# A change to a kernel

A Trainium2 kernel in raw Bass. Each change is traced through the code before it is run; then its result is given, and at the end why.

## The inputs

From the reference program:

~~~python
D_MODEL = 2048
BATCH = 1
SEQ = 256
DEPTH = 1
POOL_WIDTH = D_MODEL // 2
POOL_WINDOWS = (2, 4, 8, 16)
POOL_GROUPS = len(POOL_WINDOWS)
POOL_GROUP_DIM = POOL_WIDTH // POOL_GROUPS
SB_HEAD_DIM = 128
SB_HEADS = (D_MODEL // 2) // SB_HEAD_DIM
SB_WIDTH = SB_HEADS * SB_HEAD_DIM
N_BRANCHES = 2
IN_WIDTH = POOL_WIDTH + 3 * SB_WIDTH + N_BRANCHES * D_MODEL
D_FF = 4 * D_MODEL
Q_BLOCK = 128
N_MOD = 6
EPS = 1e-6
ATTN_WIDTH = D_MODEL // 2
ATTN_HEAD_DIM = 128
ATTN_HEADS = ATTN_WIDTH // ATTN_HEAD_DIM
DILATED_BRANCHES = ((128, 1), (512, 4), (2048, 16))
ROPE_THETA = 500000.0
ROPE_DIM = ATTN_HEAD_DIM // 4
HG_WIDTH = D_MODEL - ATTN_WIDTH
HG_EXPAND = 128
HG_HEADS = HG_WIDTH // HG_EXPAND
HG_CHUNK = 64
MIX_WIDTH = ATTN_WIDTH + HG_WIDTH
IN_COLS = 3 * ATTN_WIDTH + 4 * HG_WIDTH
D_FF_2 = 4 * D_MODEL
_drawn_inputs = setup_inputs
def setup_inputs(seed=0):
    out = dict(first_inputs(seed))
    for name, value in second_inputs(seed + 1).items():
        if name != "x":
            out[name + "_2"] = value
    return out
def setup_inputs(seed=0):
    import zlib
    import numpy as np
    out = dict(_drawn_inputs(seed))
    spreads = {}
    factors = {'norm1_w': 5.295,
     'q_norm_w': 8.0,
     'k_norm_w': 8.0,
     'pool_scale': 3.775,
     'norm1_w_2': 4.807,
     'q_norm_w_2': 8.0,
     'k_norm_w_2': 8.0,
     'attn_out_norm_w_2': 36.458,
     'hg_lb_logits_2': 8.0,
     'hg_norm_w_2': 8.0,
     'norm2_w_2': 11.031,
     'norm2_w': 3.852}
    for name, (base, spread) in spreads.items():
        noise = np.random.default_rng([zlib.crc32(name.encode()), seed]).standard_normal(out[name].shape)
        drawn = base * np.exp(spread * noise) if base else spread * noise
        out[name] = __import__('jax').numpy.asarray(drawn.astype(out[name].dtype))
    for name, factor in factors.items():
        out[name] = (out[name] * factor).astype(out[name].dtype)
    return out
~~~

## The kernel

This version passes the check below. Parts that the changes do not touch are left out, as marked.

~~~python
from contextlib import ExitStack
import numpy as np
import concourse.bass as bass
from concourse import mybir
F32 = mybir.dt.float32
F32R = mybir.dt.float32r
I32 = mybir.dt.int32
ALU = mybir.AluOpType
ACT = mybir.ActivationFunctionType
AX = mybir.AxisListType.X
D = 2048
S = 256
KT = D // 128
EPS = 1e-6
# ... lines 15 to 22 left out
class Op:
    def __init__(self, eng, sem=None, value=0):
        self.eng, self.sem, self.value, self.used = eng, sem, value, False
class Queues:
# ... lines 27 to 30 left out
    def put(self, eng, fn, waits):
        op = Op(eng, self.sems[eng])
        for w in waits:
            w.used = True
        self.q[eng].append((waits, fn, op))
        return op
    def pe(self, fn, *waits):
        return self.put("pe", fn, waits)
    def act(self, fn, *waits):
        return self.put("act", fn, waits)
    def dve(self, fn, *waits):
        return self.put("dve", fn, waits)
    def pool(self, fn, *waits):
        return self.put("pool", fn, waits)
    def dma(self, eng, sem, out, in_, *waits):
        n = self.counts[id(sem)] = self.counts.get(id(sem), 0) + 16
        op = Op("dma", sem, n)
        for w in waits:
            w.used = True
        self.q[eng].append((waits, lambda e: e.dma_start(out, in_), op))
# ... lines 51 to 58 left out
    def play(self, name, e):
        seen = {}
        for waits, fn, op in self.q[name]:
            need = {}
            for w in waits:
# ... lines 64 to 76 left out
def constants():
    i = np.arange(128)
    s, t = i[:, None], i[None, :]
    sq = {
# ... lines 81 to 91 left out
    for w in (2, 4, 8, 16):
        src, dst = p[:, None], p[None, :]
# ... lines 94 to 119 left out
def two_pi_parts(scale):
    import math
    left = [math.pi * 2 * scale]
    parts = []
    rest = 2 * math.pi
    for bits in (9, 9, 9):
# ... lines 126 to 128 left out
        parts.append(v * scale)
        rest -= v
    parts.append(float(np.float32(rest)) * scale)
    return parts
def program(nc, I, C, out):
    ctx = ExitStack()
    with ctx:
        Q = Queues(nc, ctx)
        pe, act, dve, pool = Q.pe, Q.act, Q.dve, Q.pool
        def sb(name, shape, dt=F32, stack=ctx):
            return stack.enter_context(nc.sbuf_tensor(name, shape, dt))
        def sem(name):
            return ctx.enter_context(nc.semaphore(name))
        PS = ctx.enter_context(nc.psum_tensor("PS", [128, 8, 512], F32))
        RAW = sb("RAW", [128, NR, 1024])
        WH = sb("WH", [128, NH, 1024], F32R)
        WL = sb("WL", [128, NH, 1024], F32R)
        AH = sb("AH", [128, KT, S], F32R)
        AL = sb("AL", [128, KT, S], F32R)
        X = sb("X", [128, 2, D])
        ACC = sb("ACC", [128, D])
        G = sb("G", [128, D])
        SQ = sb("SQ", [128, 2 * 128])
        VC = sb("VC", [128, 112])
# ... lines 153 to 162 stand in the diff
        misc = {}
        def load(name, dst, src, *waits):
            if name not in misc:
                misc[name] = sem("s_" + name)
            return Q.dma("pool", misc[name], dst, src, *waits)
        def mm(o, l, r, start, stop, *waits):
            return pe(lambda e: e.matmul(o, l, r, start=start, stop=stop, skip_group_check=True), *waits)
        def tr(o, i, *waits):
            return pe(lambda e: e.transpose(o, i, ident), *waits)
        def tt(o, a, b, op, *waits):
            return dve(lambda e: e.tensor_tensor(o, a, b, op), *waits)
        def ts(o, a, s1, s2, op0, op1, *waits):
            if s2 is None:
                return dve(lambda e: e.tensor_scalar(o, a, s1, None, op0), *waits)
            return dve(lambda e: e.tensor_scalar(o, a, s1, s2, op0, op1), *waits)
        def stt(o, a, s, b, op0, op1, *waits):
            return dve(lambda e: e.scalar_tensor_tensor(out=o, in0=a, scalar=s, in1=b, op0=op0, op1=op1), *waits)
        def af(o, i, f, *waits, **kw):
            return act(lambda e: e.activation(o, i, f, **kw), *waits)
        def red(o, i, op, *waits):
            return dve(lambda e: e.tensor_reduce(o, i, AX, op), *waits)
        f32 = lambda ap: ap.bitcast(F32)
        plan = []
        def plan_w(name, w, k0, nk, n0):
            for k in range(k0, k0 + nk, 2):
                src = w[k * 128:(k + 2) * 128, n0:n0 + 512].rearrange("(t p) n -> p t n", p=128)
                plan.append(("w", name, src))
        def ada_chunks(w, g, blk):
            v = w.rearrange("(p t) n -> p t n", t=16)
            return [("a", (blk, g, t, h), v[:, t, g * D + h * 1024:g * D + (h + 1) * 1024])
                    for t in range(16) for h in range(2)]
        def spread(part, groups, a, b):
            todo = [c for g in groups for c in g + [None] * 6][:-6]
            n, mixed, done = b - a, list(part[:a]), 0
            for i, item in enumerate(part[a:b]):
                mixed.append(item)
                while done * n < (i + 1) * len(todo):
                    if todo[done] is not None:
                        mixed.append(todo[done])
                    done += 1
            return mixed + list(part[b:])
# ... lines 204 to 218 left out
        ada1 = [ada_chunks(I["w_ada"][0], g, 0) for g in range(6)]
        ada2 = [ada_chunks(I["w_ada_2"][0], g, 1) for g in range(6)]
        seg_in1(range(0, 16))
        for n in range(4):
            plan_w("aup", I["w_a_up"][0], 0, 8, n * 512)
        for n in range(4):
            plan_w("bup", I["w_b_up"][0], 0, 8, n * 512)
        for n in range(4):
            plan_w("wo", I["w_o"][0], 0, 16, n * 512)
        head_plan, plan = plan, []
# ... lines 229 to 232 left out
        for n in range(4):
            plan_w("out2", I["w_out_2"][0], 8, 8, n * 512)
        for n in range(4):
            plan_w("out2", I["w_out_2"][0], 0, 8, n * 512)
        in2_plan, plan = plan, []
# ... lines 238 to 244 stand in the diff
        raw_rel = [[] for _ in range(NR)]
        w_rel = [[] for _ in range(NH)]
        state = {"emit": 0, "w": 0, "got": 0}
# ... lines 248 to 254 left out
        def emit_next():
            j = state["emit"]
            state["emit"] += 1
            kind, info, src = plan[j]
            slot = j % NR
            flat = RAW[:, slot, :]
            if kind == "w":
                d = Q.dma("sp", raw_sem[slot], flat.rearrange("p (t n) -> p t n", t=2), src, *raw_rel[slot])
                b = state["w"] % NH
                state["w"] += 1
                hi = af(WH[:, b, :], flat, ACT.Copy, d, *w_rel[b])
                lo = tt(WL[:, b, :], flat, f32(WH[:, b, :]), ALU.subtract, hi, d, *w_rel[b])
                raw_rel[slot] = [hi, lo]
                conv.append((info, b, hi, lo))
                return True
            d = Q.dma("sp", raw_sem[slot], flat, src, *raw_rel[slot])
# ... lines 271 to 341 left out
        for name, n in rows:
            src = I[name][0].rearrange("(r c) -> r c", c=128)
# ... lines 344 to 350 left out
        def vc(name, t=0):
            return VC[:, vcol[name] + t:vcol[name] + t + 1]
# ... lines 353 to 364 left out
        def load_gate(blk, g):
            src = I["b_ada" if blk == 0 else "b_ada_2"][0:1, g * D:(g + 1) * D].partition_broadcast(128)
# ... lines 367 to 380 left out
        def finish_ada(blk, g, ops):
# ... lines 382 to 389 left out
            dst = 4 * blk + {0: 1, 1: 0, 3: 3, 4: 2}[g]
# ... lines 391 to 412 left out
        def linear(name, nk, hi, lo, ready, evac, k0=0, late=False):
            b = 2 * (pair[0] % 2)
            pair[0] += 1
            for k in range(0, nk, 2):
                _, s, h, l = get(name)
                for kk in range(2):
                    kt = k0 + k + kk
                    wh = WH[:, s, kk * 512:(kk + 1) * 512]
                    wl = WL[:, s, kk * 512:(kk + 1) * 512]
                    for t in range(2):
                        o = PS[:, b + t, :]
                        first, last = k + kk == 0, k + kk == nk - 1
                        ah, al = hi[:, kt, t * 128:(t + 1) * 128], lo[:, kt, t * 128:(t + 1) * 128]
                        w = [h, l, *ready[kt]] + (bank_rel[b + t] if first else [])
                        mm(o, ah, wh, first, False, *w)
                        mm(o, ah, wl, False, False)
                        m = mm(o, al, wh, False, last)
                w_rel[s] = [m]
                if k + 2 < nk:
                    after_chunk()
            finish_block(b, evac, m, late)
        def linear_t(name, hi, lo, ready, evac):
            b = 2 * (pair[0] % 2)
            pair[0] += 1
            for k in range(0, KT, 2):
                _, s, h, l = get(name)
                for kk in range(2):
                    kt = k + kk
                    first, last = kt == 0, kt == KT - 1
                    for j in range(4):
# ... lines 443 to 445 left out
                        w = [h, l, *ready[kt]] + (bank_rel[b + j // 2] if first else [])
                        mm(o, wh, hi[:, kt, :], first and j % 2 == 0, False, *w)
                        mm(o, wh, lo[:, kt, :], False, False)
                        m = mm(o, wl, hi[:, kt, :], False, last)
                w_rel[s] = [m]
# ... lines 451 to 470 stand in the diff
                    cols = slice(n * 512, (n + 1) * 512)
                    sc = SS[:, 10 + t:11 + t]
                    if t == 0:
                        ops[t, n] = ts(xn[:, t, cols], X[:, t, cols], sc, None, ALU.mult, None, r)
                    else:
                        ops[t, n] = af(xn[:, t, cols], X[:, t, cols], ACT.Copy, r, scale=sc)
            return ops
        def normed_t(mod, hi, lo, xn, h, x_ops, dst_rel, ready):
# ... lines 479 to 484 stand in the diff
                    o = PS[:, bk, (k % 2) * 256:(k % 2) * 256 + 256]
                    for t in range(2):
                        w = bank_rel[bk] if k % 2 == 0 and t == 0 else []
                        m = tr(o[:, t * 128:(t + 1) * 128], xn[:, t, k * 128:(k + 1) * 128], xs[t, k // 4], lq, *w)
                vs = []
                for k in (k2, k2 + 1):
                    o = PS[:, bk, (k % 2) * 256:(k % 2) * 256 + 256]
                    vs.append(ts(h[:, k % 4, :], o, a_col[:, k:k + 1], b_col[:, k:k + 1], ALU.mult, ALU.add,
# ... lines 493 to 503 stand in the diff
            try:
                next(gen)
                side.append(gen)
# ... lines 507 to 513 left out
        def split_from_psum(ps, hi, lo, scale, *waits):
            if scale is None:
                c = af(hi, ps, ACT.Copy, *waits)
                l = tt(lo, ps, f32(hi), ALU.subtract, c)
            else:
                c = af(hi, ps, ACT.Copy, *waits, scale=scale)
                l = stt(lo, ps, scale, f32(hi), ALU.mult, ALU.subtract, c)
# ... lines 521 to 525 left out
        def squares(dump, t, n, *waits):
            return af(dump, X[:, t, n * 512:(n + 1) * 512], ACT.Square, *waits, accum_out=SS[:, 4 * t + n:4 * t + n + 1])
        def squares_later(ops, rel, dump, t, n, x):
            def emit():
                ops[t, n] = squares(dump, t, n, x)
                rel[t] = [ops[t, n]]
# ... lines 532 to 538 left out
        def ff(name, hi, lo, ready, fa, fb, store):
# ... lines 540 to 545 left out
            f_ready = [None] * 16
            f_rel = [[], []]
            rel = [[], []]
# ... lines 549 to 551 left out
            def first(r):
                half = r % 2
                for cb in range(2):
                    def evac(j, ps, m, cb=cb):
                        base = 8 * half + 4 * cb + 2 * j
                        a = af(rl[:, j, :], ps, ACT.Relu, m, *rel[j])
                        hh = fa[:, base:base + 2, :].rearrange("p a b -> p (a b)")
                        ll = fb[:, base:base + 2, :].rearrange("p a b -> p (a b)")
                        c = af(hh, rl[:, j, :], ACT.Square, a, *f_rel[half])
                        s = af(fs[:, j, :], rl[:, j, :], ACT.Square, a, *rel[j])
                        l = tt(ll, fs[:, j, :], f32(hh), ALU.subtract, s, c, *f_rel[half])
                        rel[j] = [l, c]
                        f_ready[base] = f_ready[base + 1] = [c, l]
                        return [a]
                    linear_t(name + "1", hi, lo, ready, evac)
            def second(r):
                half = r % 2
                for n in range(4):
                    cols = slice(n * 512, (n + 1) * 512)
                    def evac(t, ps, m, n=n, cols=cols):
                        f_rel[half] = [m]
                        a = acc[:, t, cols]
                        if r == 0:
                            acc_op[t, n] = af(a, ps, ACT.Copy, m)
                            return [acc_op[t, n]]
                        v = tt(a, ps, a, ALU.add, m, acc_op[t, n])
                        acc_op[t, n] = v
                        if r < 7:
                            return [v]
                        p = tt(tmp[:, t, :], a, G[:, cols], ALU.mult, v, *g_now, *trel[t])
                        x = tt(X[:, t, cols], X[:, t, cols], tmp[:, t, :], ALU.add, p)
                        trel[t] = [x]
                        xout[t, n] = x
                        if not store:
                            squares_later(xout, trel, tmp[:, t, :], t, n, x)
                        if store:
                            Q.dma("pool", s_out, out[0, t * 128:(t + 1) * 128, cols], X[:, t, cols], x)
# ... lines 589 to 595 stand in the diff
                    first(r + 1)
                second(r)
            g_rel = [xout[t, n] for t in range(2) for n in range(4)]
            st.close()
            return [[xout[t, n] for n in range(4)] for t in range(2)]
        def plain_t(src, ops, hi, lo, ks, ready, dst_rel, scale=None, per=1):
            for k in ks:
                bk = 4 + k % 4
                for t in range(2):
                    w = bank_rel[bk] if t == 0 else []
                    m = tr(PS[:, bk, t * 128:(t + 1) * 128], src(t, k), *ops(t, k), *w)
                r = split_from_psum(PS[:, bk, 0:256], hi[:, k, :], lo[:, k, :],
                                    None if scale is None else scale(k), m, *dst_rel)
                bank_rel[bk] = r
                ready[k] = r
                if (k + 1) % per == 0:
                    yield
        phase.close()
        at_ = ExitStack()
        BH = sb("BH", [128, KT, S], F32R, at_)
        BL = sb("BL", [128, KT, S], F32R, at_)
        UQ = sb("UQ", [128, 4, 2, 1024], F32, at_)
        SG = sb("SG", [128, 2, D], F32, at_)
        TMP = sb("TMP", [128, 2, 512], F32, at_)
        ST = sb("ST", [128, 512], F32, at_)
# ... lines 621 to 627 stand in the diff
            bk = 4 + (k2 // 2) % 3
            for k in (k2, k2 + 1):
                for t in range(2):
                    m = tr(PS[:, bk, (k % 2) * 256 + t * 128:(k % 2) * 256 + t * 128 + 128],
                           xn[:, t, k * 128:(k + 1) * 128], xs[t], lq, *(bank_rel[bk] if k == k2 and t == 0 else []))
            c = af(xT[:, k2:k2 + 2, :].rearrange("p a s -> p (a s)"), PS[:, bk, :], ACT.Copy, m)
            bank_rel[bk] = [c]
# ... lines 635 to 640 left out
        a_ready, vs = [], []
        for k in range(KT + 2):
            if k < KT:
                v = ts(xT[:, k, :], xT[:, k, :], a_col[:, k:k + 1], b_col[:, k:k + 1], ALU.mult, ALU.add,
                       xt_ops[k // 2], *mods)
                vs.append((v, af(AH[:, k, :], xT[:, k, :], ACT.Copy, v)))
            if k >= 2:
                v, c = vs[k - 2]
                l = tt(AL[:, k - 2, :], xT[:, k - 2, :], f32(AH[:, k - 2, :]), ALU.subtract, c)
                a_ready.append([c, l])
        last_norm = [a_ready[-1][1], *a_ready[-2]]
        PM = SG[:, 0, 0:1536]
# ... lines 653 to 662 left out
        def proj1(n):
            which, half = n // 2, n % 2
            def evac(t, ps, m):
                dst = UQ[:, which, t, half * 512:(half + 1) * 512]
                a = af(dst, ps, ACT.Copy, m, *last_norm, *(pool_done if which == 3 else []))
                u_ops[which, t, half] = a
                if which not in (1, 2):
                    return [a]
                s = af(TMP[:, t, :], ps, ACT.Square, m, *last_norm, *tmp_rel[t])
                r = red(MS[:, which - 1, t, half * 4:half * 4 + 4], heads(TMP[:, t, :]), ALU.add, s)
                tmp_rel[t] = [r]
                q_ms[which, t, half] = r
                return [s]
            linear("in1", 16, AH, AL, a_ready, evac, late=True)
        b_ready = [None] * 16
        def pooling():
            for g in range(4):
                for c in range(2):
                    o = PS[:, 4, c * 256:c * 256 + 256]
                    m0, m1 = PM[:, g * 384:g * 384 + 256], PM[:, g * 384 + 256:g * 384 + 384]
# ... lines 683 to 723 left out
        QKT = UQ[:, 0, 0, :].rearrange("p (b x) -> p b x", b=2)
# ... lines 725 to 728 left out
        def stick(h):
            b = h % 2
            qk, e1, e2, e3 = QKT[:, b, :], E1[:, b, :], E2[:, b, :], E3[:, b, :]
            T, Z, E, O = PS[:, 4, :], PS[:, 5, :], PS[:, 6, :], PS[:, 7, :]
# ... lines 733 to 769 left out
            b_ready[8 + h] = split_from_psum(O[:, 0:256], BH[:, 8 + h, :], BL[:, 8 + h, :], None, m)
            bank_rel[7] = b_ready[8 + h]
# ... lines 772 to 783 left out
                    except StopIteration:
                        gens.remove(g)
                yield
# ... lines 787 to 837 stand in the diff
        b1 = ExitStack()
        BH = sb("BH1", [128, KT, S], F32R, b1)
        BL = sb("BL1", [128, KT, S], F32R, b1)
        pn = ExitStack()
        h2 = [None] * KT
        xn = sb("xn1", [128, 2, D], F32, pn)
        hn = sb("hn1", [128, 4, 256], F32, pn)
        start(normed_t(1, BH, BL, xn, hn, [[xw[t, n] for n in range(4)] for t in range(2)], [a_last[0], *b_last, *m_ready[15]], h2))
        x_ops = ff("ff", BH, BL, h2, AH, AL, False)
# ... lines 847 to 861 left out
        POS = sb("POS", [128, 2], I32, b2)
# ... lines 863 to 872 left out
        a_ready = [None] * KT
# ... lines 874 to 899 left out
        def in2(n):
            if n < 6:
                which, half = n // 2, n % 2
                def evac(t, ps, m):
                    a = af(QK[:, which, t, half * 512:(half + 1) * 512], ps, ACT.Copy, m, *f_used)
                    ak_op[which, t, half] = a
                    return [a]
                return linear("in2", 16, AH, AL, a_ready, evac, late=True)
            which, half = {3: 0, 4: 1, 5: 2, 6: 3}[n // 2], n % 2
            cols = slice(half * 512, (half + 1) * 512)
            def evac(t, ps, m):
                dst = planes[which][:, t, cols]
                a_last[:] = [m]
                if which == 2:
                    hg_op[2, t, half] = af(dst, ps, ACT.Copy, m, *a_ready[15])
                    return [hg_op[2, t, half]]
                if which in (0, 3):
                    s = af(dst, ps, ACT.Sigmoid, m, *a_ready[15])
                    o = stt(dst, ps, HD ** -0.5 if which == 0 else 1.0, dst, ALU.mult, ALU.mult, s)
                    hg_op[which, t, half] = o
                    return [o]
                s = af(TS[:, t, :], ps, ACT.Sigmoid, m, *ts_rel[t])
                a = tt(TS[:, t, :], TS[:, t, :], LB[:, 1, cols], ALU.mult, s, *lb_op)
                b = tt(TS[:, t, :], TS[:, t, :], LB[:, 0, cols], ALU.add, a)
                hg_op[1, t, half] = ts(dst, TS[:, t, :], -1.0, 1.0, ALU.mult, ALU.add, b, *f_done)
                c = ts(TS[:, t, :], TS[:, t, :], 2.0 ** -64, None, ALU.max, None, b, hg_op[1, t, half])
                def log_f():
                    yield
                    yield
                    o = af(HK[:, 1, t, cols], TS[:, t, :], ACT.Ln, c, *a_ready[15])
                    hg_op[4, t, half] = o
# ... lines 931 to 937 stand in the diff
        lv3 = lambda ap: ap.rearrange("p (l s) -> p l s", s=128)
        last_t = []
        def hgrn(i):
# ... lines 941 to 953 left out
            e0 = af(EX[:, 0:512], PS[:, 4, :], ACT.Exp, m, *rel["EX"])
            e1 = af(EX[:, 512:1024], PS[:, 5, :], ACT.Exp, m2)
            c = af(XT[:, :], X7[:, 0:256], ACT.Copy, m3, *rel["XT"])
# ... lines 957 to 960 left out
                loaded.append(load("cn", CN, C["cn"], *last_t))
            yield
            nq, nk = 8 if t == 1 else 7, 7
# ... lines 964 to 975 stand in the diff
                for l in range(4 * part, 4 * part + 4):
                    o = PS[:, 6, (l % 4) * 128:(l % 4) * 128 + 128]
                    if l == 0:
# ... lines 979 to 983 left out
                v = tt(MP[:, d], PS[:, 6, :], CL[:, d], ALU.mult, m, l_cl, *rel["MP"])
# ... lines 985 to 987 left out
                p[part] = tt(MP[:, q], MP[:, q], MP[:, q2], ALU.add, v)
                if part == 0:
                    rel["XT"] = [m]
                    yield
            rel["KP"] = rel["QP"] = [m]
            if t == 1:
                m = mm(X7[:, 256:384], K7, QP[:, 896:1024], True, True, *rel["K7w"], *bank_rel[7])
                ca = af(A2[:, 128:256], X7[:, 256:384], ACT.Copy, m, *rel["A1"])
                bank_rel[7] = [ca]
                rel["K7"] = rel["QP"] = [m]
            v = tt(MP[:, 0:256], MP[:, 0:256], MP[:, 512:768], ALU.add, *p)
            v = tt(A2[:, 0:128], MP[:, 0:128], MP[:, 128:256], ALU.add, v, *rel["A0"])
            rel["MP"] = [v]
            yield
            yield
            O = X7[:, 384:512]
            m = mm(O, A2[:, 0:128], HG[:, 1, t, hs], True, t == 0, v, hg_op[2, t, hh], *bank_rel[7])
            rel["A0"] = [m]
# ... lines 1006 to 1008 left out
            o_op[t, h] = af(HG[:, 0, t, hs], O, ACT.Copy, m)
            bank_rel[7] = [o_op[t, h]]
        MS2 = SM[:, 8:40].rearrange("p (a t h) -> p a t h", a=2, t=2)
        RS2 = SM[:, 40:72].rearrange("p (a t h) -> p a t h", a=2, t=2)
        OS = SM[:, 72:88].rearrange("p (t h) -> p t h", t=2)
        OR = SM[:, 88:104].rearrange("p (t h) -> p t h", t=2)
# ... lines 1015 to 1021 left out
        loaded, trig, wb_loaded, hg_end, in2_end = [], [], [], [], []
        mix_hl = []
        mix_h, mix_a = [None] * 8, [None] * 8
        def gate_mix():
# ... lines 1026 to 1028 left out
            hg_end.extend([o_op[t, h] for t in range(2) for h in range(8)])
            hk.close()
            mix_hl.extend([sb("MHI", [128, 8, S], F32R, b2), sb("MLO", [128, 8, S], F32R, b2)])
            for half in range(2):
                cols = slice(half * 512, (half + 1) * 512)
                hh = slice(half * 4, half * 4 + 4)
                for t in range(2):
                    d = MP[:, 512 * t:512 * t + 512]
                    o = HG[:, 0, t, cols]
                    s = af(d, o, ACT.Square, *hg_end, *rel["MP"])
                    s = red(OS[:, t, hh], heads(d), ALU.add, s)
# ... lines 1040 to 1045 stand in the diff
                while (3, 1, half) not in hg_op:
                    yield
                cols = slice(half * 512, (half + 1) * 512)
                for t in range(2):
                    o = HG[:, 0, t, cols]
                    hs_rdy[t, half] = tt(o, o, HG[:, 2, t, cols], ALU.mult, q[t, half], hg_op[3, t, half])
                yield
                yield from plain_t(lambda t, k: HG[:, 0, t, k * 128:(k + 1) * 128], lambda t, k: [hs_rdy[t, k // 4]],
                                   *mix_hl, range(4 * half, 4 * half + 4), mix_h, hg_end, lambda k: vc("hg_norm_w_2"), 2)
        def angles():
            l_cf = load("cf", CF, C["freq"], *f_done)
            wb_loaded.append(load("wbq", WB[:, 0, :], I["q_norm_w_2"][0:1, :].partition_broadcast(128), *f_done))
            wb_loaded.append(load("wbk", WB[:, 1, :], I["k_norm_w_2"][0:1, :].partition_broadcast(128), *f_done))
            for _ in range(3):
                yield
            pf = SM[:, 104:106]
            v = dve(lambda e: e.tensor_copy(pf, POS[:, :]), l_pos)
            for t in range(2):
                o = ts(ang[:, t * 16:(t + 1) * 16], CF, pf[:, t:t + 1], None, ALU.mult, None, v, l_cf, *f_done)
            yield
            for scale in (2.0 ** 24, 2.0 ** 12, 1.0):
                magic = 12582912.0
                o = ts(kk, ang, float(1.0 / (2 * np.pi * scale)), magic, ALU.mult, ALU.add, o)
                o = ts(kk, kk, -magic, None, ALU.add, None, o)
                for part in two_pi_parts(scale):
                    o = stt(ang, kk, -part, ang, ALU.mult, ALU.add, o)
                yield
            o = ts(ang, ang, float(np.float32(np.pi)), -float(np.float32(np.pi)), ALU.min, ALU.max, o)
            r_neg = ts(r, ang, -1.0, None, ALU.mult, None, o)
            o = tt(r, r, ang, ALU.max, r_neg)
            o = ts(r, r, -1.0, float(np.pi / 2), ALU.mult, ALU.add, o)
# ... lines 1077 to 1080 left out
        def rope(half):
            nonlocal g_rel
            hh = slice(half * 4, half * 4 + 4)
            cols = slice(half * 512, (half + 1) * 512)
            for a in range(2):
                for t in range(2):
                    s = af(RT, QK[:, a, t, cols], ACT.Square, ak_op[a, t, half], *rel["RT"])
# ... lines 1088 to 1093 stand in the diff
                    yield
                    x1, x2 = x[:, :, 0:16], x[:, :, 16:32]
                    c3 = cs[:, t * 16:(t + 1) * 16].unsqueeze(1).broadcast_to([128, 4, 16])
                    s3 = sn[:, t * 16:(t + 1) * 16].unsqueeze(1).broadcast_to([128, 4, 16])
# ... lines 1098 to 1102 left out
                    v = tt(x1, p[0], p[1], ALU.subtract, w0, w1, w3)
                    v = tt(x2, p[2], p[3], ALU.add, w2, w3, v)
                    rel["RT"] = [v]
                    rope_op[a, t, half] = v
                    yield
            g_rel = [*g_rel, v]
# ... lines 1109 to 1121 stand in the diff
                    m = tr(T[:, a * 256 + t * 128:a * 256 + t * 128 + 128], QK[:, a, t, hs], rope_op[a, t, h // 4], *bank_rel[4])
            c = af(qk, T, ACT.Copy, m, *q_rel[b])
            bank_rel[4] = [c]
            yield
            yield
# ... lines 1127 to 1138 stand in the diff
            rc = dve(lambda e: e.reciprocal(rr[:, 6:8], rr[:, 4:6]), s0, s1)
            yield
            yield
# ... lines 1142 to 1144 left out
            p_rel[b] = [m, s1]
            c = af(pt, W[:, 0:384], ACT.Copy, m, *pt_rel[b])
# ... lines 1147 to 1150 left out
            mm(O[:, 0:128], pt[:, 0:128], QK[:, 2, 0, hs], True, True, *w)
            mm(O[:, 128:256], pt[:, 128:256], QK[:, 2, 0, hs], False, False)
            m = mm(O[:, 128:256], pt[:, 256:384], QK[:, 2, 1, hs], False, True)
            pt_rel[b] = [m]
# ... lines 1155 to 1161 stand in the diff
        def attention_norm():
            v = []
            for t in range(2):
                w = [at_op[t, h] for h in range(8)]
                s = af(MP[:, :], QK[:, 0, t, :], ACT.Square, *w, *rel["MP"], accum_out=SM[:, 124 + t:125 + t])
                rel["MP"] = [s]
                v.append(s)
            r = rsqrt_small(SM[:, 126:128], SM[:, 124:126], 1024, *v)
            for t in range(2):
                att[t] = af(QK[:, 0, t, :], QK[:, 0, t, :], ACT.Copy, r, scale=SM[:, 126 + t:127 + t])
# ... lines 1172 to 1180 left out
        def dilated_attention():
# ... lines 1182 to 1187 left out
            yield from plain_t(lambda t, k: QK[:, 0, t, k * 128:(k + 1) * 128], lambda t, k: [att[t]],
                               AH, AL, range(8), mix_a, a_last, lambda k: vc("attn_out_norm_w_2", k), 2)
# ... lines 1190 to 1200 left out
        in2_end.append(a_last[0])
        oa_op = {}
        hg_read = [rel["XT"][0], *rel["A0"], *rel["A1"]]
# ... lines 1204 to 1220 stand in the diff
                x = tt(X[:, t, cols], X[:, t, cols], o, ALU.add, u, *x_ops[t])
# ... lines 1222 to 1228 stand in the diff
        b2.close()
        b3 = ExitStack()
        BH2 = sb("BH2", [128, KT, S], F32R, b3)
        BL2 = sb("BL2", [128, KT, S], F32R, b3)
        pn = ExitStack()
        xn = sb("xn3", [128, 2, D], F32, pn)
        hn = sb("hn3", [128, 4, 256], F32, pn)
        h2 = [None] * KT
        x_ops = [[xw[t, n] for n in range(4)] for t in range(2)]
        start(normed_t(3, BH2, BL2, xn, hn, x_ops, [a_last[0], *x_ops[0], *x_ops[1]], h2))
        ff("fg", BH2, BL2, h2, AH, AL, True)
# ... lines 1240 to 1280 left out
~~~

## The check

Each version is built for the chip and then run in the instruction-level simulator with its race detector on. The run must end, and the outputs must be finite and agree with the reference within bounds. A version can fail by a data race, a semaphore race, a deadlock, NaN or inf, wrong values, a read of memory that it has not written, or a refusal by the build. The simulator fills memory that was never written with NaN and refuses most reads of bytes that still belong to an earlier tile.

## Change 1, to the kernel above

~~~diff
--- before.py
+++ after.py
@@ -153,10 +153,10 @@
         BC = sb("BC", [128, 192])
         CS = sb("CS", [128, 64])
         MOD = sb("MOD", [128, 8, KT])
-        SM = sb("SM", [128, 132])
+        SM = sb("SM", [128, 160])
         SS = sb("SS", [128, 12])
-        NT = sb("NT", [128, 3, 16])
-        nt_rel = []
+        NT = sb("NT", [128, 2, 3, 16])
+        nt_rel = {"pool": [], "dve": []}
         ident, ones = SQ[:, 0:128], SQ[:, 128:256]
         raw_sem = [sem(f"s_raw{i}") for i in range(NR)]
         s_out = sem("s_out")
@@ -238,7 +238,7 @@
         seg_ff("fg", I["w_ff1_2"][0], I["w_ff2_2"][0])
         fg_plan, plan = plan, []
         plan = (ada1[0] + ada1[1]
-                + spread(head_plan, [ada1[2], ada1[3], ada1[4]], 0, 180)
+                + spread(head_plan, [ada1[2], ada1[3], ada1[4]], 0, 150)
                 + spread(ff_plan, [ada1[5], ada2[0], ada2[1], ada2[3], ada2[4]], 0, 240)
                 + spread(in2_plan, [ada2[2]], 48, 112)
                 + spread(fg_plan, [ada2[5]], 0, 160))
@@ -451,20 +451,28 @@
                 if k + 2 < KT:
                     after_chunk()
             finish_block(b, evac, m, True)
-        def rsqrt_small(dst, src, n, *waits):
+        def rsqrt_small(dst, src, n, *waits, eng="pool"):
             w = dst.shape[-1]
-            x, y, z = NT[:, 0, 0:w], NT[:, 1, 0:w], NT[:, 2, 0:w]
-            a = ts(x, src, 1.0 / n, EPS, ALU.mult, ALU.add, *waits, *nt_rel)
-            o = ts(y.bitcast(I32), x.bitcast(I32), -0.5, 1597463007.0, ALU.mult, ALU.add, a, *nt_rel)
+            put = pool if eng == "pool" else dve
+            nt, rel = NT[:, 0 if eng == "pool" else 1], nt_rel[eng]
+            x, y, z = nt[:, 0, 0:w], nt[:, 1, 0:w], nt[:, 2, 0:w]
+            def scale(o, a, s1, s2, *waits):
+                return put(lambda e: e.tensor_scalar(o, a, s1, s2, ALU.mult, ALU.add), *waits)
+            def step(o, a, b, op, *waits):
+                return put(lambda e: e.tensor_tensor(o, a, b, op), *waits)
+            a = scale(x, src, 1.0 / n, EPS, *waits, *rel)
+            o = scale(y.bitcast(I32), x.bitcast(I32), -0.5, 1597463007.0, a, *rel)
+            a = scale(x, x, -0.5, 0.0, o)
             for i in range(3):
-                o = tt(z, y, y, ALU.mult, o)
-                o = stt(z, z, -0.5, x, ALU.mult, ALU.mult, o, a)
-                o = stt(dst if i == 2 else y, z, 1.5, y, ALU.add, ALU.mult, o)
-            nt_rel[:] = [o]
+                o = step(z, y, y, ALU.mult, o)
+                o = step(z, z, x, ALU.mult, o, a)
+                o = scale(z, z, 1.0, 1.5, o)
+                o = step(dst if i == 2 else y, z, y, ALU.mult, o)
+            rel[:] = [o]
             return o
         def norm_rows(xn, x_ops):
             tot = red(SS[:, 8:10], SS[:, 0:8].rearrange("p (t n) -> p t n", t=2), ALU.add, *[o for t in x_ops for o in t])
-            r = rsqrt_small(SS[:, 10:12], SS[:, 8:10], D, tot)
+            r = rsqrt_small(SS[:, 10:12], SS[:, 8:10], D, tot, eng="dve")
             ops = {}
             for n in range(4):
                 for t in range(2):
@@ -479,6 +487,13 @@
             xs = norm_rows(xn, x_ops)
             a_col, b_col, mods = mod_cols(mod)
             hrel = [[], []]
+            def low(k2, c):
+                two = hi[:, k2:k2 + 2, :].rearrange("p a s -> p (a s)")
+                h2k = h[:, k2 % 4:k2 % 4 + 2, :].rearrange("p a s -> p (a s)")
+                l = tt(lo[:, k2:k2 + 2, :].rearrange("p a s -> p (a s)"), h2k, f32(two), ALU.subtract, c, *dst_rel)
+                hrel[k2 % 4 // 2] = [l]
+                ready[k2] = ready[k2 + 1] = [c, l]
+            last = None
             for k2 in range(0, KT, 2):
                 bk = 4 + (k2 // 2) % 4
                 for k in (k2, k2 + 1):
@@ -493,11 +508,12 @@
                                  m, *mods, *hrel[k2 % 4 // 2]))
                 bank_rel[bk] = [vs[1]]
                 h2k = h[:, k2 % 4:k2 % 4 + 2, :].rearrange("p a s -> p (a s)")
-                hi2 = hi[:, k2:k2 + 2, :].rearrange("p a s -> p (a s)")
-                c = af(hi2, h2k, ACT.Copy, *vs, *dst_rel)
-                l = tt(lo[:, k2:k2 + 2, :].rearrange("p a s -> p (a s)"), h2k, f32(hi2), ALU.subtract, c, *dst_rel)
-                hrel[k2 % 4 // 2] = [l]
-                ready[k2] = ready[k2 + 1] = [c, l]
+                c = af(hi[:, k2:k2 + 2, :].rearrange("p a s -> p (a s)"), h2k, ACT.Copy, *vs, *dst_rel)
+                if last:
+                    low(*last)
+                last = (k2, c)
+                if k2 == KT - 2:
+                    low(*last)
                 if k2 >= 4:
                     yield
         def start(gen):
@@ -589,7 +605,7 @@
                         return [v]
                     if r == 7:
                         g_now = g_op[(0 if name == "ff" else 1, 5)]
-                    linear(name + "2", 8, fa, fb, f_ready, evac, k0=8 * half, late=r < 7)
+                    linear(name + "2", 8, fa, fb, f_ready, evac, k0=8 * half, late=n < 3 or r < 7)
             first(0)
             for r in range(8):
                 if r + 1 < 8:
@@ -621,7 +637,7 @@
         lt, neglt, nge, nones = [ST[:, 128 * i:128 * i + 128] for i in range(4)]
         xn, xT = SG, UQ[:, 2:4, :, :].rearrange("p a t n -> p (a t n)").rearrange("p (k s) -> p k s", s=S)
         sq = [af(xn[:, t, :], X[:, t, :], ACT.Square, lx, accum_out=SS[:, 8 + t:9 + t]) for t in range(2)]
-        r = rsqrt_small(SS[:, 10:12], SS[:, 8:10], D, *sq)
+        r = rsqrt_small(SS[:, 10:12], SS[:, 8:10], D, *sq, eng="dve")
         xs = [af(xn[:, t, :], X[:, t, :], ACT.Copy, r, scale=SS[:, 10 + t:11 + t]) for t in range(2)]
         xt_ops = []
         for k2 in range(0, KT, 2):
@@ -787,51 +803,51 @@
         side.append(all_heads(stick, 8, 2))
         sg_op = {}
         for n in range(4):
-            def evac(t, ps, m):
+            def evac(t, ps, m, n=n):
                 sg_op[t, n] = af(SG[:, t, n * 512:(n + 1) * 512], ps, ACT.Sigmoid, m, *pool_done)
                 return [sg_op[t, n]]
-            linear("in1", 16, AH, AL, a_ready, evac)
+            linear("in1", 16, AH, AL, a_ready, evac, late=True)
         drain_side()
         SB = UQ[:, 1:3, :, :].rearrange("p a t n -> p (a t n)").rearrange("p (t n) -> p t n", t=2)
         sb_free = [qk_raw[a, t] for a in range(2) for t in range(2)] + [e3_rel[0][0], e3_rel[1][0]]
         a_last = []
         sig = {}
         for n in range(4):
-            def evac_g(t, ps, m):
+            def evac_g(t, ps, m, n=n):
                 sig[t, n] = af(SB[:, t, n * 512:(n + 1) * 512], ps, ACT.Sigmoid, m, *sb_free)
                 a_last[:] = [m]
                 return [sig[t, n]]
-            linear("in1", 16, AH, AL, a_ready, evac_g)
+            linear("in1", 16, AH, AL, a_ready, evac_g, late=True)
         for n in range(4):
             cols = slice(n * 512, (n + 1) * 512)
-            def evac_a(t, ps, m):
+            def evac_a(t, ps, m, n=n, cols=cols):
                 sg_op[t, n] = tt(SG[:, t, cols], ps, SG[:, t, cols], ALU.mult, m, sg_op[t, n])
                 return [sg_op[t, n]]
-            linear("aup", 8, BH, BL, b_ready, evac_a)
+            linear("aup", 8, BH, BL, b_ready, evac_a, late=True)
         m_ready = [None] * KT
         for n in range(4):
             cols = slice(n * 512, (n + 1) * 512)
-            def evac_b(t, ps, m):
+            def evac_b(t, ps, m, n=n, cols=cols):
                 v = tt(SB[:, t, cols], ps, SB[:, t, cols], ALU.mult, m, sig[t, n])
                 sg_op[t, n] = tt(SG[:, t, cols], SG[:, t, cols], SB[:, t, cols], ALU.add, v, sg_op[t, n])
                 return [v]
-            linear("bup", 8, BH, BL, b_ready, evac_b, k0=8)
+            linear("bup", 8, BH, BL, b_ready, evac_b, k0=8, late=True)
             side.append(plain_t(lambda t, k: SG[:, t, k * 128:(k + 1) * 128], lambda t, k: [sg_op[t, k // 4]],
                                 AH, AL, range(4 * n, 4 * n + 4), m_ready, a_last))
-        b_last = [sg_op[0, 3], sg_op[1, 3]]
         TM = UQ[:, 0, :, 0:512]
         tm_rel = [list(pool_done) + sb_free, list(pool_done) + sb_free]
         xw = {}
         for n in range(4):
             cols = slice(n * 512, (n + 1) * 512)
-            def evac(t, ps, m):
+            def evac(t, ps, m, n=n, cols=cols):
                 v = tt(TM[:, t, :], ps, G[:, cols], ALU.mult, m, *g_op[(0, 2)], *tm_rel[t])
                 x = tt(X[:, t, cols], X[:, t, cols], TM[:, t, :], ALU.add, v, lx)
                 squares_later(xw, tm_rel, TM[:, t, :], t, n, x)
                 a_last[:] = [m]
                 return [v]
-            linear("wo", 16, AH, AL, m_ready, evac)
+            linear("wo", 16, AH, AL, m_ready, evac, late=n < 3)
         drain_side()
+        b_last = [sg_op[0, 3], sg_op[1, 3]]
         g_rel = [xw[t, n] for t in range(2) for n in range(4)]
         flush()
         at_.close()
@@ -931,7 +947,7 @@
                     ts_rel[t] = [o]
                 start(log_f())
                 return [s]
-            linear("in2", 16, AH, AL, a_ready, evac, late=which not in (1, 3))
+            linear("in2", 16, AH, AL, a_ready, evac, late=which != 3)
         rel = {k: [] for k in ("EX", "QP", "KP", "MP", "XT", "A0", "A1", "K7", "K7w", "RT")}
         rel["RT"] = f_done
         o_op = {}
@@ -964,12 +980,12 @@
             qt = XT[:, 0:128].unsqueeze(1).broadcast_to([128, nq, 128])
             kt = XT[:, 128:256].unsqueeze(1).broadcast_to([128, nk, 128])
             qp = tt(lv3(QP[:, 0:128 * nq]), lv3(EX[:, 0:128 * nq]), qt, ALU.mult, e0, e1, c, *rel["QP"])
-            yield
             kp = tt(lv3(KP[:, 0:896]), lv3(EX[:, 0:896]), kt, ALU.mult, e0, e1, c, *rel["KP"])
             rel["EX"] = [qp, kp]
             if t == 0:
                 k7 = tt(K7, EX[:, 896:1024], XT[:, 128:256], ALU.mult, e1, c, *rel["K7"])
                 rel["EX"] = rel["K7w"] = [k7]
+            yield
             yield
             p = [None, None]
             for part in range(2):
@@ -1040,6 +1056,7 @@
                     s = rsqrt_small(OR[:, t, hh], OS[:, t, hh], 128, s)
                     rel["MP"] = [s]
                     yield
+                    yield
                     q[t, half] = tt(heads(o), heads(o), wide(OR[:, t, hh], 128), ALU.mult, s)
                     yield
             for half in range(2):
@@ -1088,6 +1105,7 @@
                     s = red(MS2[:, a, t, hh], heads(RT), ALU.add, s)
                     rr = rsqrt_small(RS2[:, a, t, hh], MS2[:, a, t, hh], 128, s)
                     yield
+                    yield
                     x = heads(QK[:, a, t, cols])
                     v = tt(x, x, wide(RS2[:, a, t, hh], 128), ALU.mult, rr, ak_op[a, t, half])
                     v = tt(x, x, WB[:, a, :].unsqueeze(1).broadcast_to([128, 4, 128]), ALU.mult, v, *wb_loaded)
@@ -1109,13 +1127,13 @@
         QT2 = QP[:, :].rearrange("p (b x) -> p b x", b=2)
         P2 = KP[:, 0:768].rearrange("p (b x) -> p b x", b=2)
         PT2 = EX[:, 0:768].rearrange("p (b x) -> p b x", b=2)
-        R2 = SM[:, 108:124].rearrange("p (b x) -> p b x", b=2)
-        q_rel, p_rel, pt_rel, r_rel = [hg_end, hg_end], [hg_end, hg_end], [hg_end, hg_end], [[], []]
+        R2 = SM[:, 128:160].rearrange("p (b x) -> p b x", b=4)
+        q_rel, p_rel, pt_rel, r_rel = [hg_end, hg_end], [hg_end, hg_end], [hg_end, hg_end], [[]] * 4
         at_op = {}
         def dilated(h):
             b = h % 2
             hs = slice(h * 128, (h + 1) * 128)
-            qk, p, pt, rr = QT2[:, b, :], P2[:, b, :], PT2[:, b, :], R2[:, b, :]
+            qk, p, pt, rr = QT2[:, b, :], P2[:, b, :], PT2[:, b, :], R2[:, h % 4, :]
             T, Z, W, O = PS[:, 4, :], PS[:, 5, :], PS[:, 6, :], PS[:, 7, 0:256]
             for a in range(2):
                 for t in range(2):
@@ -1127,12 +1145,14 @@
             mm(Z[:, 0:128], qk[:, 0:128], qk[:, 256:384], True, False, c, *bank_rel[5])
             q_rel[b] = [mm(Z[:, 128:384], qk[:, 128:256], qk[:, 256:512], False, False)]
             m = mm(Z[:, 0:384], ident, CN, False, True, *loaded)
-            m0 = red(rr[:, 0:1], Z[:, 0:128], ALU.max, m, *r_rel[b])
+            m0 = red(rr[:, 0:1], Z[:, 0:128], ALU.max, m, *r_rel[h % 4])
             m1 = red(rr[:, 1:2], Z[:, 128:384], ALU.max, m)
             n = ts(rr[:, 2:4], rr[:, 0:2], -INV_SQRT, None, ALU.mult, None, m0, m1)
+            yield
             x0 = af(p[:, 0:128], Z[:, 0:128], ACT.Exp, n, *p_rel[b], bias=rr[:, 2:3], scale=INV_SQRT)
             x1 = af(p[:, 128:384], Z[:, 128:384], ACT.Exp, n, *p_rel[b], bias=rr[:, 3:4], scale=INV_SQRT)
             bank_rel[5] = [x0, x1]
+            yield
             v = tt(p, p, CC, ALU.mult, x0, x1, *loaded)
             s0 = red(rr[:, 4:5], p[:, 0:128], ALU.add, v)
             s1 = red(rr[:, 5:6], p[:, 128:384], ALU.add, v)
@@ -1155,7 +1175,7 @@
             o0 = af(QK[:, 0, 0, hs], O[:, 0:128], ACT.Copy, m, rc, scale=rr[:, 6:7])
             o1 = af(QK[:, 0, 1, hs], O[:, 128:256], ACT.Copy, m, rc, scale=rr[:, 7:8])
             bank_rel[7] = [o0, o1]
-            r_rel[b] = [o0, o1]
+            r_rel[h % 4] = [o0, o1]
             at_op[0, h], at_op[1, h] = o0, o1
             yield
         att = [None, None]
@@ -1204,17 +1224,17 @@
         for n in range(4):
             while mix_h[1] is None or (n > 0 and mix_h[7] is None):
                 tick()
-            def evac(t, ps, m):
+            def evac(t, ps, m, n=n):
                 oa_op[t, n] = af(HG[:, 1 + n // 2, t, (n % 2) * 512:(n % 2) * 512 + 512], ps, ACT.Copy, m, *hg_read,
                                  *hs_rdy.values())
                 return [oa_op[t, n]]
-            linear("out2", 8, *mix_hl, mix_h, evac)
+            linear("out2", 8, *mix_hl, mix_h, evac, late=n < 3)
         drain_side()
         xw = {}
         flush()
         for n in range(4):
             cols = slice(n * 512, (n + 1) * 512)
-            def evac(t, ps, m):
+            def evac(t, ps, m, n=n, cols=cols):
                 o = HG[:, 1 + n // 2, t, (n % 2) * 512:(n % 2) * 512 + 512]
                 v = tt(o, ps, o, ALU.add, m, oa_op[t, n])
                 u = tt(o, o, G[:, cols], ALU.mult, v, *g_op[(1, 2)])
@@ -1222,7 +1242,7 @@
                 squares_later(xw, [[], []], o, t, n, x)
                 a_last[:] = [m]
                 return [v]
-            linear("out2", 8, AH, AL, mix_a, evac)
+            linear("out2", 8, AH, AL, mix_a, evac, late=n < 3)
         g_rel = [xw[t, n] for t in range(2) for n in range(4)]
         flush()
         drain_side()
~~~

### Trace

1. Hunks in order.
 - Head: `SM` grows 132 to 160 columns, `NT` becomes `[128, 2, 3, 16]`, and `nt_rel` becomes a dict.
 - Plan: the head spread ends at 150, not 180.
 - `rsqrt_small`: runs on Pool by default, on DVE for `norm_rows` and the first norm.
 - `normed_t`: the `lo` subtract runs one pair later.
 - `ff`, `in1`, `aup`, `bup`, `wo`, `out2`: more blocks take `late`, and closures bind `n` and `cols`. `b_last` moves below `wo`.
 - `in2`: `which == 1` becomes late.
 - `hgrn`: `kp` and `k7` move ahead of a yield.
 - `gate_mix`, `rope`: one more yield each.
 - `dilated`: two more yields; `R2` moves to columns 128:160, four deep.

2. `SM` and `NT` add 112 + 192 = 304 bytes per partition. `NR` and `NH` are left out, so the total cannot be formed. Growth is small.

3. Plan. Three ada groups give 96 + 12 = 108 entries, now over 150 items. If `seg_in1` gives 16 blocks of 8, the head has 128 + 16 + 16 + 32 = 192 items, so 150 falls inside `bup`. The modulations come sooner and `wo` still follows. The `finish_ada` body is left out.

4. `rsqrt_small`, arithmetic. x is the mean plus EPS and y the seed, then `a = scale(x, x, -0.5, 0.0, o)`, whose wait covers the seed's read of x. Each trip gives z = y², z = -0.5·x·y², z + 1.5, then y·z: the old Newton step. Trip 2 writes `dst`. Parameters are bound per call, so the lambdas do not bind late.

5. Is this legal on Pool? The operands `OR`, `OS`, `RS2`, `MS2` and `SM` are SBUF tensors. The Trainium skill's GPSIMD page says Pool cannot reach PSUM and that Pool program order does not hold one core behind another. Each instruction here stays on its own partitions and also names its predecessor `o`. Printed consumers wait on the result: `q[t, half]` on `s`, the rope multiply on `rr`, `att[t]` on `r`. The two engines have separate `NT` planes with `rel[:] = [o]`, so scratch is not shared.

6. Could Pool DMAs ahead of an rsqrt deadlock? `load` and the output DMAs share that queue. Every wait is an `Op` already emitted, and each queue plays in emission order, so no printed wait points forward. No cycle can form.

7. `normed_t`. At k2 = 0 `last` becomes (0, c). At k2 = 2 `low(0)` sets `hrel[0]`. At k2 = 4 the `h` writes of half 0 wait on `hrel[0] = [l]`, which follows both readers, since `l` waits for `c`. At k2 = 14 both `low(12)` and `low(14)` run. Does `ready` stay ahead of `linear_t`? At the first yield (k2 = 4) `ready[0..3]` are set, where formerly 0..5 were. With one step per chunk, chunk i needs 2i + 1 and has 2i + 3. The margin shrinks but holds.

8. Late blocks and PSUM. `b = 2 * (pair[0] % 2)` alternates banks 0/1 and 2/3, so `bank_rel` is needed again two blocks later. A late evacuation is recorded by then. `finish_block` and `after_chunk` bodies are left out.

9. `bup` plus `plain_t`. The generator for n is appended with `sg_op[t, k // 4]` read when stepped. Could it pick up the `evac_a` entry? It would if a step ran before the pending `evac_b`. The earliest step is the first `after_chunk` of the next block. Whether flush precedes the step there is in omitted lines, so no printed line shows the bad order. This remains the main open risk.

10. AH and AL reuse. `plain_t` expands `*dst_rel`, the live list `a_last`. The `evac_g` of n = 3 sets it well before `bup`. `wo` changes `a_last` only after block 0 has needed all of `m_ready`. The new place of `b_last` reads the final adds, and the last `wo` block is not late, so `xw[t, 3]` exists when `g_rel` is formed.

11. `squares_later` dumps into `TM`. Does the next `v` overwrite it unordered? The emit sets `rel[t]`. Evacuations are a whole block apart, with 3 or 7 `after_chunk` calls between, and the last `ff` and `wo` blocks keep `late` false.

12. `ff` at r = 7: blocks 0 to 2 are late and `evac` already binds `n` and `cols`. Block 3 is immediate, so `xout[t, 3]` exists before `g_rel`.

13. `in2`, `which == 1`: `log_f` starts when the evacuation is emitted, and `which` is local to the call. `hgrn` consumes `hg_op[4, ...]` through lines left out. The shift is small beside the two yields `log_f` already takes.

14. `hgrn`: `kp` now sits with `qp`. `rel["KP"] = rel["QP"] = [m]` is set in one place, so `kp` is safe where `qp` already was. `k7` writes after `rel["K7"]`, which is set in that same stage.

15. `gate_mix` and `rope`: the extra yield only delays emission; `rel["RT"]` was already held across yields. `out2` waits with `while mix_h[1] is None`, then takes chunks 0 to 3. Whether `mix_h[4]` is set by chunk 2 depends on omitted ticking, so the four extra yields in `gate_mix` carry some risk.

16. `dilated`, with heads two steps apart as for `stick` (the dilated call is left out).
 - Z matmuls at step 2, exponentials at 3, sums at 4, W at 6 and, if the four omitted lines hold two yields, O at 8.
 - Head h+1 takes bank 5 at step 4, after `bank_rel[5]` at 3.
 - Head h+2 writes `p` at step 7, after `p_rel` at 6, and `pt` at 10, after 8.
 - `rr` at depth two would be rewritten at step 6 while O reads it at 8. At depth four head h+4 writes at 10, after `r_rel[h % 4]`.
 - `[[]] * 4` is only index-assigned, so the alias does no harm.

17. `R2` now takes in old columns 128:132. No printed line uses those. `attention_norm` uses 124:128, so there is no overlap.

18. Weighing: no certain fault is found. The riskiest access is the transpose of `SG` by `plain_t` behind a late `evac_b`. It closes through `lambda t, k: [sg_op[t, k // 4]]`, evaluated at the step, provided the pending evacuation is emitted first. A failure there would be a data race on `SG`; a missing `ready` entry would be a build error. The forecast is that it will pass.

Verdict before the run: it passes the check (chance of passing: 73 in 100).

### Result

The version failed with a data race.

~~~text
PsumBankConflict: PSUM bank conflict (core 0): DVE READ(PS) and the earlier PE WRITE(PS) both use PSUM bank 5, partitions 0-31, and nothing orders them: the earlier instruction is PE instruction #9015 and engine DVE is only synchronized with PE instructions through #8998.
Prior Instruction I-13530 :  PE Matmult out=[dt.float32@PS_set+2688:[[4096, 128], [1, 128]]] in=[dt.float32@SQ_set:[[256, 128], [1, 128]], dt.float32@HG_set+1664:[[6144, 128], [1, 128]]] start_tensor_calc=True stop_tensor_calc=True is_transpose=True tile_size=(128, 128) tile_position=(0, 0)  update:S[s_pe]++1
Current Instruction I-27228 : DVE TensorReduce wait:S[s_pe]>=814 out=[dt.float32@SM_set+152:[[160, 128], [1, 1]]] in=[dt.float32@PS_set+2560:[[4096, 128], [1, 128]]] op=AluOpType.max axis=AxisListType.X  update:S[s_dve]++1
~~~

## Trying a fix

The current instruction is `m0` in `dilated`: `SM_set+152` is column 128 + 3 * 8, so `h % 4` is 3, and it reads `Z` in bank 5. The earlier PE write takes `HG_set+1664`, plane 0, t = 1, column 640: k = 5 of the `plain_t` in `gate_mix`, with bank 4 + 5 % 4 = 5. The yield added after `n` splits the `Z` matmuls from `bank_rel[5] = [x0, x1]`. `gate_mix` runs in that gap, and its transpose takes the old `bank_rel[5]`, so it waits for neither maxima nor exponentials. A repair must record bank 5's last readers before yielding. Removing this yield does so for every bank user; another bank in `plain_t` would protect against that generator only. The other printed stages release their banks before yielding, or likely do.

~~~diff
--- before.py
+++ after.py
@@ -1149,5 +1149,4 @@
             m1 = red(rr[:, 1:2], Z[:, 128:384], ALU.max, m)
             n = ts(rr[:, 2:4], rr[:, 0:2], -INV_SQRT, None, ALU.mult, None, m0, m1)
-            yield
             x0 = af(p[:, 0:128], Z[:, 0:128], ACT.Exp, n, *p_rel[b], bias=rr[:, 2:3], scale=INV_SQRT)
             x1 = af(p[:, 128:384], Z[:, 128:384], ACT.Exp, n, *p_rel[b], bias=rr[:, 3:4], scale=INV_SQRT)
~~~

The `Z` matmuls, maxima, exponentials and `bank_rel[5]` are now emitted in one stage, so a later bank 5 transpose waits for both exponentials, which follow the maxima through `n`. The second new yield, the four `R2` slots and the rest of the change stay. With heads two steps apart, `p` is rewritten at step 6 after its transposes at 5. No space is added. The remaining risk is a second fault after this point, such as a late `out2` block. Chance of passing: 82 in 100.

The patched version passed the check.

The conflict is gone and no second fault showed; the patched version was not run on a chip. The patch cures the fault and gives up one of the two added yields in `dilated`. "A repair must record bank 5's last readers before yielding" is too strong: the bank choice in `plain_t` is another place to mend. Head spacing and "or likely do" rest on left-out lines.

## Why change 1 failed

The deciding rule is the code's: `bank_rel` protects a bank only if it is assigned before other code that uses this bank can be emitted. Before the change no yield stood between the Z matmuls and that assignment.

A chip could be harmed too. By the Trainium skill's PSUM page, PE and DVE meeting in one bank and quadrant is an error and not arbitrated. The transposes also overwrite columns 0:256 of Z, with no wait for the exponentials that read them.

The trace in hindsight. Step 16 went wrong. It closed bank 5 with "Head h+1 takes bank 5 at step 4, after `bank_rel[5]` at 3", assuming that only other heads use the bank. `plain_t` with `bk = 4 + k % 4` and its call in `gate_mix` were printed. That the two generators overlap hangs on left-out lines; the failing run shows that they do.

Step 15's "the extra yield only delays emission" holds for the two places it treats. For a yield between a PSUM write and its `bank_rel` assignment it does not, if other code that uses this bank can be emitted there. Step 8 checked release only for the banks of `linear`.

Step 18 ranked the `SG` transposes behind a late `evac_b` highest. The patched version keeps those lines and passed the simulator, so that race did not show there. The arithmetic of steps 2, 3 and 7 recounts correctly.

To carry over. When a yield is added to a generator, list the PSUM banks written but not yet entered in `bank_rel` at that point, and check all other code that can be emitted there for those banks, not only later instances of the same generator.
